# Matmul issue order inside `chunk`, the split-precision projection routine on the tensor engine

A Trainium2 kernel in raw Bass, reviewed for correctness before it was run.

## The reference

~~~python
import jax, jax.numpy as jnp
from jax import lax
import numpy as np
D_MODEL = 2048
BATCH = 1
SEQ = 256
DEPTH = 1
CHUNK = 64
EPS = 1e-6
A_HEADS = 8
A_DK = 128
A_DV = 128
A_CONV = 4
A_QK = A_HEADS * A_DK
A_V = A_HEADS * A_DV
B_HEADS = 4
B_DK = 128
B_DV = 256
B_GATE_RANK = 16
B_GATE_NORM = 16.0
B_QK = B_HEADS * B_DK
B_V = B_HEADS * B_DV
N_GROUPS = 4
EXP_PER_GROUP = 8
N_EXPERTS = N_GROUPS * EXP_PER_GROUP
TOPK_IN_GROUP = 2
D_FF_EXPERT = 512
ROW_BLOCK = 128
IN_SPLITS = (A_QK, A_QK, A_V, A_V, A_HEADS, A_HEADS,
             B_QK, B_QK, B_V, B_V, B_GATE_RANK, D_MODEL, D_MODEL)
IN_COLS = 2 * A_QK + 2 * A_V + 2 * A_HEADS + 2 * B_QK + 2 * B_V + B_GATE_RANK + 2 * D_MODEL
kernel_name = "hybrid_gdn_gla_hiermoe_block"
def _rmsnorm(x, w):
    xf = x.astype(jnp.float32)
    y = xf * lax.rsqrt(jnp.mean(xf * xf, axis=-1, keepdims=True) + EPS)
    return (y * w.astype(jnp.float32)).astype(x.dtype)
def _l2norm(x):
    xf = x.astype(jnp.float32)
    return xf * lax.rsqrt(jnp.sum(xf * xf, axis=-1, keepdims=True) + EPS)
def _split_cols(z):
    idx, acc = [], 0
    for s in IN_SPLITS[:-1]:
        acc += s
        idx.append(acc)
    return jnp.split(z, idx, axis=-1)
def _heads(t, n):
    b, s, _ = t.shape
    return t.reshape(b, s, n, -1).transpose(0, 2, 1, 3)
def _causal_depthwise_conv(x, w):
    k, c = w.shape
    return lax.conv_general_dilated(
        x, w[:, None, :].astype(x.dtype), window_strides=(1,), padding=[(k - 1, 0)],
        dimension_numbers=("NWC", "WIO", "NWC"), feature_group_count=c)
def _gated_delta_rule(q, k, v, beta, g):
    bsz, nh, s, dk = q.shape
    dv = v.shape[-1]
    n, c = s // CHUNK, CHUNK
    f32 = jnp.float32
    q = q.astype(f32).reshape(bsz, nh, n, c, dk) * (dk ** -0.5)
    k = k.astype(f32).reshape(bsz, nh, n, c, dk)
    v = v.astype(f32).reshape(bsz, nh, n, c, dv)
    beta = beta.astype(f32).reshape(bsz, nh, n, c)
    gc = jnp.cumsum(g.astype(f32).reshape(bsz, nh, n, c), axis=-1)
    causal = jnp.tril(jnp.ones((c, c), bool))
    strict = jnp.tril(jnp.ones((c, c), bool), -1)
    decay = jnp.exp(jnp.where(causal, gc[..., :, None] - gc[..., None, :], -jnp.inf))
    kb = k * beta[..., None]
    a_strict = jnp.where(strict, jnp.einsum("bhnid,bhnjd->bhnij", kb, k) * decay, 0.0)
    eye = jnp.eye(c, dtype=f32)
    t_mat = lax.linalg.triangular_solve(eye + a_strict, jnp.broadcast_to(eye, a_strict.shape),
                                        left_side=True, lower=True)
    u = jnp.einsum("bhnij,bhnjd->bhnid", t_mat, v * beta[..., None])
    w = jnp.einsum("bhnij,bhnjd->bhnid", t_mat, kb * jnp.exp(gc)[..., None])
    qk = jnp.einsum("bhnid,bhnjd->bhnij", q, k) * decay
    q_dec = q * jnp.exp(gc)[..., None]
    g_last = gc[..., -1]
    k_dec = k * jnp.exp(g_last[..., None] - gc)[..., None]
    def step(state, xs):
        u_n, w_n, qk_n, qd_n, kd_n, gl_n = xs
        v_new = u_n - jnp.einsum("bhid,bhde->bhie", w_n, state)
        o = jnp.einsum("bhid,bhde->bhie", qd_n, state) + jnp.einsum("bhij,bhje->bhie", qk_n, v_new)
        state = state * jnp.exp(gl_n)[..., None, None] + jnp.einsum("bhid,bhie->bhde", kd_n, v_new)
        return state, o
    xs = tuple(jnp.moveaxis(t, 2, 0) for t in (u, w, qk, q_dec, k_dec, g_last))
    _, o = lax.scan(step, jnp.zeros((bsz, nh, dk, dv), f32), xs)
    return jnp.moveaxis(o, 0, 2).reshape(bsz, nh, s, dv)
def _gla_chunked(q, k, v, gk):
    bsz, nh, s, dk = q.shape
    dv = v.shape[-1]
    n, c = s // CHUNK, CHUNK
    f32 = jnp.float32
    def chunks(t, d):
        return jnp.moveaxis(t.astype(f32).reshape(bsz, nh, n, c, d), 2, 0)
    qs = chunks(q, dk) * (dk ** -0.5)
    ks = chunks(k, dk)
    vs = chunks(v, dv)
    bs = jnp.cumsum(chunks(gk, dk), axis=-2)
    causal = jnp.tril(jnp.ones((c, c), bool))[:, :, None]
    def step(state, xs):
        q_n, k_n, v_n, b_n = xs
        dmat = jnp.exp(jnp.where(causal, b_n[..., :, None, :] - b_n[..., None, :, :], -jnp.inf))
        attn = jnp.sum(q_n[..., :, None, :] * k_n[..., None, :, :] * dmat, axis=-1)
        o = jnp.einsum("bhij,bhje->bhie", attn, v_n) + jnp.einsum("bhid,bhde->bhie", q_n * jnp.exp(b_n), state)
        b_last = b_n[..., -1, :]
        state = state * jnp.exp(b_last)[..., None] + jnp.einsum(
            "bhid,bhie->bhde", k_n * jnp.exp(b_last[..., None, :] - b_n), v_n)
        return state, o
    _, o = lax.scan(step, jnp.zeros((bsz, nh, dk, dv), f32), (qs, ks, vs, bs))
    return jnp.moveaxis(o, 0, 2).reshape(bsz, nh, s, dv)
def _hier_moe(h, w_rg, b_rg, w_re, b_re, w1, w3, w2):
    bsz, s, d = h.shape
    t = bsz * s
    ht = h.reshape(t, d)
    lg = (ht @ w_rg).astype(jnp.float32) + b_rg.astype(jnp.float32)
    pg = jax.nn.softmax(lg, axis=-1)
    p_top, g_idx = lax.top_k(pg, 1)
    le = jnp.einsum("td,dge->tge", ht, w_re).astype(jnp.float32) + b_re.astype(jnp.float32)
    le_sel = jnp.take_along_axis(le, jnp.broadcast_to(g_idx[:, :, None], (t, 1, EXP_PER_GROUP)), axis=1)[:, 0]
    l2, e_idx = lax.top_k(le_sel, TOPK_IN_GROUP)
    gate = jax.nn.softmax(l2, axis=-1) * p_top
    expert = g_idx * EXP_PER_GROUP + e_idx
    n_assign = t * TOPK_IN_GROUP
    e_flat = expert.reshape(-1)
    tok_flat = jnp.repeat(jnp.arange(t, dtype=jnp.int32), TOPK_IN_GROUP)
    w_flat = gate.reshape(-1).astype(h.dtype)
    order = jnp.argsort(e_flat)
    e_s, tok_s, w_s = e_flat[order], tok_flat[order], w_flat[order]
    counts = jnp.bincount(e_flat, length=N_EXPERTS)
    start = jnp.cumsum(counts) - counts
    padded = (counts + ROW_BLOCK - 1) // ROW_BLOCK * ROW_BLOCK
    pad_end = jnp.cumsum(padded)
    pad_start = pad_end - padded
    dest = pad_start[e_s] + jnp.arange(n_assign) - start[e_s]
    n_rows = ((n_assign + ROW_BLOCK - 1) // ROW_BLOCK + N_EXPERTS) * ROW_BLOCK
    row_tok = jnp.zeros((n_rows,), jnp.int32).at[dest].set(tok_s)
    row_w = jnp.zeros((n_rows,), h.dtype).at[dest].set(w_s)
    n_blk = n_rows // ROW_BLOCK
    blk_exp = jnp.minimum(jnp.searchsorted(pad_end, jnp.arange(n_blk) * ROW_BLOCK, side="right"),
                          N_EXPERTS - 1)
    xs = ht[row_tok].reshape(n_blk, ROW_BLOCK, d)
    def expert_rows(args):
        xb, e = args
        return (jax.nn.silu(xb @ w1[e]) * (xb @ w3[e])) @ w2[e]
    yb = lax.map(expert_rows, (xs, blk_exp)).reshape(n_rows, d)
    out = jnp.zeros((t, d), h.dtype).at[row_tok].add(yb * row_w[:, None])
    return out.reshape(bsz, s, d)
def _layer(x, norm_mix, w_in, conv_a, a_log, dt_bias, a_norm, w_gk2, b_gk, b_norm,
           w_oa, w_ob, w_out, norm_ffn, w_rg, b_rg, w_re, b_re, w1, w3, w2):
    bsz, s, _ = x.shape
    h = _rmsnorm(x, norm_mix)
    z = h @ w_in
    aq, ak, av, az, abeta, aalpha, bq, bk, bv, bg, blr, mix_a, mix_b = _split_cols(z)
    qkv = jax.nn.silu(_causal_depthwise_conv(jnp.concatenate([aq, ak, av], axis=-1), conv_a))
    aq, ak, av = jnp.split(qkv, [A_QK, 2 * A_QK], axis=-1)
    beta = jax.nn.sigmoid(abeta.astype(jnp.float32)).transpose(0, 2, 1)
    g = (-jnp.exp(a_log.astype(jnp.float32))
         * jax.nn.softplus(aalpha.astype(jnp.float32) + dt_bias.astype(jnp.float32))).transpose(0, 2, 1)
    oa = _gated_delta_rule(_l2norm(_heads(aq, A_HEADS)), _l2norm(_heads(ak, A_HEADS)),
                           _heads(av, A_HEADS), beta, g).astype(x.dtype)
    oa = _rmsnorm(oa.transpose(0, 2, 1, 3), a_norm) * jax.nn.silu(az.reshape(bsz, s, A_HEADS, A_DV))
    ya = oa.reshape(bsz, s, A_V) @ w_oa
    gk = jax.nn.log_sigmoid((blr @ w_gk2 + b_gk).astype(jnp.float32)) / B_GATE_NORM
    ob = _gla_chunked(_heads(bq, B_HEADS), _heads(bk, B_HEADS), _heads(bv, B_HEADS),
                      _heads(gk, B_HEADS)).astype(x.dtype)
    ob = _rmsnorm(ob.transpose(0, 2, 1, 3), b_norm) * jax.nn.silu(bg.reshape(bsz, s, B_HEADS, B_DV))
    yb = ob.reshape(bsz, s, B_V) @ w_ob
    x = x + (jax.nn.sigmoid(mix_a) * ya + jax.nn.sigmoid(mix_b) * yb) @ w_out
    x = x + _hier_moe(_rmsnorm(x, norm_ffn), w_rg, b_rg, w_re, b_re, w1, w3, w2)
    return x
def setup_inputs(seed: int = 0) -> dict:
    key = jax.random.key(seed)
    ks = jax.random.split(key, 24)
    L, D = DEPTH, D_MODEL
    nrm = jax.random.normal
    dt = jnp.exp(jax.random.uniform(ks[4], (L, A_HEADS)) * (jnp.log(0.1) - jnp.log(0.001)) + jnp.log(0.001))
    return {
        "x": nrm(ks[0], (BATCH, SEQ, D), jnp.float32),
        "norm_mix": 1.0 + 0.01 * nrm(ks[1], (L, D)),
        "w_in": nrm(ks[2], (L, D, IN_COLS)) * D ** -0.5,
        "conv_a": nrm(ks[3], (L, A_CONV, 2 * A_QK + A_V)) * A_CONV ** -0.5,
        "a_log": jnp.log(jax.random.uniform(ks[5], (L, A_HEADS), minval=1.0, maxval=16.0)),
        "dt_bias": dt + jnp.log(-jnp.expm1(-dt)),
        "a_norm": 1.0 + 0.01 * nrm(ks[6], (L, A_DV)),
        "w_gk2": nrm(ks[7], (L, B_GATE_RANK, B_QK)) * B_GATE_RANK ** -0.5,
        "b_gk": 0.1 * nrm(ks[8], (L, B_QK)),
        "b_norm": 1.0 + 0.01 * nrm(ks[9], (L, B_DV)),
        "w_oa": nrm(ks[10], (L, A_V, D)) * A_V ** -0.5,
        "w_ob": nrm(ks[11], (L, B_V, D)) * B_V ** -0.5,
        "w_out": nrm(ks[12], (L, D, D)) * D ** -0.5,
        "norm_ffn": 1.0 + 0.01 * nrm(ks[13], (L, D)),
        "w_rg": nrm(ks[14], (L, D, N_GROUPS)) * D ** -0.5,
        "b_rg": 0.01 * nrm(ks[15], (L, N_GROUPS)),
        "w_re": nrm(ks[16], (L, D, N_GROUPS, EXP_PER_GROUP)) * D ** -0.5,
        "b_re": 0.01 * nrm(ks[17], (L, N_GROUPS, EXP_PER_GROUP)),
        "w1": nrm(ks[18], (L, N_EXPERTS, D, D_FF_EXPERT)) * D ** -0.5,
        "w3": nrm(ks[19], (L, N_EXPERTS, D, D_FF_EXPERT)) * D ** -0.5,
        "w2": nrm(ks[20], (L, N_EXPERTS, D_FF_EXPERT, D)) * D_FF_EXPERT ** -0.5,
        "norm_final": 1.0 + 0.01 * nrm(ks[21], (D,)),
    }
def reference(x, norm_mix, w_in, conv_a, a_log, dt_bias, a_norm, w_gk2, b_gk, b_norm,
              w_oa, w_ob, w_out, norm_ffn, w_rg, b_rg, w_re, b_re, w1, w3, w2, norm_final):
    for l in range(DEPTH):
        x = _layer(x, norm_mix[l], w_in[l], conv_a[l], a_log[l], dt_bias[l], a_norm[l], w_gk2[l],
                   b_gk[l], b_norm[l], w_oa[l], w_ob[l], w_out[l], norm_ffn[l], w_rg[l], b_rg[l],
                   w_re[l], b_re[l], w1[l], w3[l], w2[l])
    return _rmsnorm(x, norm_final)
_drawn_inputs = setup_inputs
def setup_inputs(seed=0):
    import zlib
    import numpy as np
    out = dict(_drawn_inputs(seed))
    spreads = {}
    factors = {'norm_mix': 3.005,
     'a_norm': 8.0,
     'b_norm': 4.419,
     'norm_ffn': 3.853,
     'b_rg': 64.0,
     'b_re': 39.336,
     'norm_final': 30.522}
    for name, (base, spread) in spreads.items():
        noise = np.random.default_rng([zlib.crc32(name.encode()), seed]).standard_normal(out[name].shape)
        drawn = base * np.exp(spread * noise) if base else spread * noise
        out[name] = __import__('jax').numpy.asarray(drawn.astype(out[name].dtype))
    for name, factor in factors.items():
        out[name] = (out[name] * factor).astype(out[name].dtype)
    return out
~~~

## The kernel before

This version passed the check below.

Parts that the change does not touch are left out, as marked.

~~~python
from contextlib import ExitStack
import concourse.bass as bass
from concourse import mybir
F32 = mybir.dt.float32
F32R = mybir.dt.float32r
I32 = mybir.dt.int32
ALU = mybir.AluOpType
ACT = mybir.ActivationFunctionType
AX = mybir.AxisListType
P = 128
D = 2048
SEQ = 256
NM = SEQ // P
KT = D // P
CB = 512
NC = D // CB
HT = KT // 2
SLOT = HT * CB
CT = 4
CHUNK = CT * CB
HALF = D // 2
BCH = KT // CT
EPS = 1e-6
A_HEADS, A_D, TAPS = 8, 128, 4
B_HEADS, B_DK, B_DV, RANK = 4, 128, 256, 16
GATE_NORM = 16.0
GH = 4
NG = A_HEADS // GH
GU = GH * NM
QSCALE = float(A_D) ** -0.5
AQ = A_HEADS * A_D
BQK, BV = B_HEADS * B_DK, B_HEADS * B_DV
C_AQ, C_AK, C_AV, C_AZ = 0, AQ, 2 * AQ, 3 * AQ
C_BETA = 4 * AQ
C_BQ = C_BETA + 2 * A_HEADS
C_BK = C_BQ + BQK
C_BV = C_BK + BQK
C_BG = C_BV + BV
C_LR = C_BG + BV
C_MA = C_LR + RANK
C_MB = C_MA + D
NSM = 2 * A_HEADS + RANK
LEVELS = [1 << i for i in range(7)]
GROUPS, EPG = 4, 8
NE = GROUPS * EPG
FF = 512
FT = FF // P
CAP = 64
PAIRS = NE // 2
NEG = -3.0e38
SMALL = 16 * 12
PRE = 2
BLOCKS = ([("gla", i, C_BQ + CB * i) for i in (2, 3, 0, 1, 4, 5)]
# ... lines 54 to 58 left out
def by_channel(b):
    which, i, _ = BLOCKS[b]
    return (which == "gla" and i < 2) or (which in ("gdn0", "gdn1") and i < 3)
def evicted(b):
    same = sum(by_channel(c) == by_channel(b) for c in range(b + 1))
    return ("zT" if by_channel(b) else "z"), same
Z_BLOCKS = sum(not by_channel(b) for b in range(len(BLOCKS)))
RING_A = 4
NSPLIT = 3
RAW_M = 3
RING_M = 8
MS = 2 * CT * CB
PER_PAIR = 12
UNROLL = 2
EARLY_SLOTS = 5
GLA_STEPS = (["rbc", "small", "cw", "smallT", "blrT", "gc", "gkT", "lv_eye"]
             + [f"lv{b}" for b in LEVELS] + ["kd", "bS", "bo0", "bo1", "obT0", "obT1"])
GDN_STEPS = (["gcb", "ktok", "A", "PT", "vtok", "ssq", "Y1"]
             + [f"{w}{b}" for b in LEVELS[1:] for w in ("Tt", "Y", "dU") if b > 2 or w != "Tt"]
             + ["u0", "wT", "S", "v1", "oi", "o", "oaT"])
STEPS = GLA_STEPS + [f"{s}.{g}" for g in range(NG) for s in GDN_STEPS]
CONV_ORDER = (1, 0, 2)
FIRST_BLOCKS = 2
SPAN_BLOCKS = [7, 4 + PRE, 1 + NC]
SPANS = [
# ... lines 84 to 104 left out
FILL = fillers()
def build(nc, x, norm_mix, w_in, conv_a, a_log, dt_bias, a_norm, w_gk2, b_gk, b_norm, w_oa, w_ob, w_out,
# ... lines 107 to 117 left out
    with ExitStack() as ctx:
        semaphores = {}
        def sem(name):
            if name not in semaphores:
                semaphores[name] = ctx.enter_context(nc.semaphore(name))
            return semaphores[name]
        FREE = 53200
        ARENA = nc.sbuf_base + (-nc.sbuf_base) % 32
        arena = ctx.enter_context(nc.sbuf_tensor("arena", [P, FREE], F32))
        rounds_i = ctx.enter_context(nc.sbuf_tensor("rounds_i", [P, 2], I32))
# ... lines 128 to 136 left out
        OAB = H1 + KT * SEQ
# ... lines 138 to 141 left out
        RM = at
        MIX = 6 * NM * CB + 12840 + 4 * NM * CB
        RA = RM + MIX
# ... lines 145 to 164 left out
        MASKS = at
# ... lines 166 to 216 left out
        TEMPS = at
        LAST = RM + MIX - 4 * NM * CB
# ... lines 219 to 236 left out
        T_ = names
        def zsl(which, i):
# ... lines 239 to 242 left out
            base = {"gla": Z1, "gdn0": Z0, "gdn1": Z1}[which]
            if which != "gla" and i < 3:
                return base[:, i * NM * CB:(i + 1) * NM * CB]
            return base[:, i * NM * CB:(i + 1) * NM * CB].rearrange("p (m n) -> p m n", m=NM)
# ... lines 247 to 292 left out
        MRG = TEMPS + 8192
        tb = arena[:, MRG:MRG + NM * CB].rearrange("p (m n) -> p m n", m=NM)
        tyb = arena[:, MRG + 1024:MRG + 2048].rearrange("p (m n) -> p m n", m=NM)
        psum = ctx.enter_context(nc.psum_tensor("psum", [P, 8 * CB], F32))
# ... lines 297 to 300 left out
        def drained(step):
            base, _, g = step.partition(".")
            g = int(g or 0)
            if base[0] == "Y" and base != "Y1":
                return "Y", 2 * (g * 6 + LEVELS.index(int(base[1:])))
            if base in ("Y1",) or base[:2] == "dU":
# ... lines 307 to 325 left out
        HP = P // 2
        ROWS = (slice(0, HP), slice(HP, P))
# ... lines 328 to 338 left out
        CH_MIX = BCH * len(BLOCKS)
# ... lines 340 to 345 left out
        CH_MERGE = at_chunk
        CHUNKS = CH_MERGE + BCH * NC
# ... lines 348 to 372 left out
        def _(sp):
# ... lines 374 to 408 left out
            def load_pair(pair, n, u, lo, hi):
                for j in range(lo, hi):
                    part, e = divmod(j, 2)
                    v, q = ((w1_v, w3_v, w2_v)[part // 2], part % 2)
                    slot = (PER_PAIR * u + j) % RING_M
                    sp.wait_ge(sem("slotM_free"), n * PER_PAIR + (PER_PAIR * u + j + 1))
# ... lines 415 to 469 left out
        def _(pool):
# ... lines 471 to 483 left out
            def masks(upper):
                for b in LEVELS:
                    i = nc.gpsimd.memset(mask[b], 1.0)
                link(i)
                for part in range(2):
                    for b in LEVELS:
                        mb = P // (2 * b)
                        if upper:
                            base, st = ((-1000, [[-2 * b, mb], [1000, 2], [0, b]]) if part == 0
                                        else (b - 1, [[2 * b, mb], [0, 2], [0, b]]))
                        else:
                            base, st = ((-b, [[-2 * b, mb], [-1000, 2], [0, b]]) if part == 0
                                        else (2 * b - 1, [[2 * b, mb], [0, 2], [0, b]]))
                        v = mask[b].rearrange("p (m s r) -> p m s r", s=2, r=b)
                        i = nc.gpsimd.affine_select(out=v, in_=v, compare_op=ALU.is_ge, fill=0.0, base=base,
                                                    pattern=st, channel_multiplier=1 - 2 * part)
                    link(i)
                for b in LEVELS[:-1]:
# ... lines 502 to 624 left out
            for k in range(2):
                cs = slice(k * CB, (k + 1) * CB)
                for m in range(NM):
                    pool.wait_ge(sem("xadd"), more_rounds * (8 * PAIRS) + (8 * PAIRS + 2 * k + m + 1))
                    nc.gpsimd.tensor_tensor(xn[:, m, cs], x1[:, m, cs], nfin[:, cs], ALU.mult)\
                        .then_inc(sem("pool_end"), 1)
            for m in range(NM):
# ... lines 632 to 635 left out
        def _(act):
# ... lines 637 to 641 left out
            def evac(b):
# ... lines 643 to 646 left out
                if b == 0:
                    wait(act, ("rstd", 1))
                if which == "gateA" and i == 0:
                    wait(act, ("oaT", 1))
                dst = zsl(which, i)
# ... lines 652 to 917 left out
        def _(dve):
# ... lines 919 to 948 left out
            def evac(b):
# ... lines 950 to 952 left out
                dve.wait_ge(sem("chunk"), BCH * (b + 1))
                if which == "gdn1" and i == 0:
                    wait(dve, ("obT", 2))
                dst, scale = zsl(which, i), rbc
# ... lines 957 to 1011 left out
            for u in range(GU):
                sl = slice(u * P, (u + 1) * P)
                i = nc.vector.tensor_tensor_scan(T_["bT"][:, sl], ones, T_["bE"][:, sl], 0.0, ALU.mult, ALU.add)
            link(i)
# ... lines 1016 to 1099 left out
            for g in range(NG):
                s = f".{g}"
                Zb = Z0 if g == 0 else Z1
                c = [Zb[:, i * 1024:(i + 1) * 1024] for i in range(3)]
                hs_g = slice(g * GH, (g + 1) * GH)
                def per_unit(t):
                    return mh(t)[:, :, hs_g].rearrange("p n h -> p h n").unsqueeze(3).to_broadcast([P, GH, NM, P])
# ... lines 1107 to 1225 left out
            for j, (c, a_at, b_at, end) in enumerate(MERGE):
                cs = slice(c * CB, (c + 1) * CB)
                if j == 0:
                    dve.wait_ge(sem("z"), Z_BLOCKS)
                sp_.follow(b_at)
                dve.wait_ge(sem("chunk"), b_at)
                for m in range(NM):
                    i = stt(gateA[:, m, cs], gateA[:, m, cs], 1.0, bank(2 + m), ALU.add, ALU.mult)
                i.then_inc(sem("gya"), 1)
                sp_.follow(end)
# ... lines 1236 to 1245 left out
                dve.wait_ge(sem("gya"), j + 1)
                tt(gateA[:, :, cs], gateA[:, :, cs], tyb, ALU.add).then_inc(sem("merged"), 1)
                dve.wait_ge(sem("merged"), j + 1)
                if j:
# ... lines 1250 to 1252 left out
            for c in range(NC):
                cs = slice(c * CB, (c + 1) * CB)
                sp_.follow(CH_MERGE + BCH * (c + 1))
                for m in range(NM):
                    if c == NC - 1 and m == 0:
                        wait(dve, ("first_part", 1))
                    else:
                        dve.wait_ge(sem("chunk"), CH_MERGE + BCH * (c + 1))
                    if c == 0 and m == 0:
                        dve.wait_ge(sem("x_back"), 16 * NM)
                    tt(x1[:, m, cs], bank(2 * (c % 2) + m), x1[:, m, cs], ALU.add).then_inc(sem("x1"), 1)
            nc.vector.memset(rt["restart_g"], 1.0)
            above = rt["above"].rearrange("p (m e j) -> p m e j", m=NM, e=2)
# ... lines 1266 to 1268 left out
            link(nc.vector.memset(rt["restart_e"].rearrange("p (s e) -> p s e", e=EPG)[:, :, 0:1], 0.0))
            dve.wait_ge(sem("sq2"), NM * NC)
            nc.vector.reduce_sum(ss2, ssp.rearrange("p (m c) -> p m c", m=NM), axis=AX.X).then_inc(sem("ss2"), 1)
            dve.wait_ge(sem("small_in"), SMALL)
            dve.wait_ge(sem("logits"), NC)
            R = GROUPS + NE
            lp = [bank(6 + m, R) for m in range(NM)]
            def m_(t):
                return t.rearrange("p (m c) -> p m c", m=NM)
            def mge(t):
                return t.rearrange("p (m g e) -> p m g e", m=NM, g=GROUPS)
            def over_e(t):
                return m_(t).unsqueeze(3).to_broadcast([P, NM, GROUPS, EPG])
            def gathered(n, b):
                dve.wait_ge(sem("gath"), n * 4 + (b + 5))
                tt(xeT[:, 4 * b:4 * b + 4, :], bank(2 + b % 2).rearrange("p (k s) -> p k s", k=4),
                   nffn[:, 4 * b:4 * b + 4].unsqueeze(2).to_broadcast([P, 4, P]), ALU.mult).then_inc(sem("xe"), 1)
            scan = nc.vector.tensor_tensor_scan
            lg = m_(rt["l"])[:, :, 0:GROUPS]
            le = m_(rt["l"])[:, :, GROUPS:R].rearrange("p m (g e) -> p m g e", g=GROUPS)
            wait(dve, ("rstd2", 1))
            for m in range(NM):
                i = stt(m_(rt["l"])[:, m, :], lp[m], rstd2[:, m:m + 1], bias, ALU.mult, ALU.add)
            link(i)
            l0 = le[:, :, 0, :]
            nc.vector.reduce_max(rt["gm"], lg, axis=AX.X)
            tt(above[:, :, :, 0:EPG], l0.unsqueeze(2).to_broadcast([P, NM, 2, EPG]),
               l0[:, :, 0:2].unsqueeze(3).to_broadcast([P, NM, 2, EPG]), ALU.is_gt)
            link(tt(above[:, :, 1, EPG:EPG + 1], l0[:, :, 0:1], l0[:, :, 1:2], ALU.is_equal))
            tt(rt["in0"], lg[:, :, 0], rt["gm"], ALU.is_ge)
            link(nc.vector.reduce_sum(m_(rt["count"]), above, axis=AX.X))
            stt(m_(rt["M0"]), m_(rt["count"]), 2.0, rt["in0"].unsqueeze(2).to_broadcast([P, NM, 2]), ALU.is_lt,
                ALU.mult).then_inc(sem("M0"), 1)
            link(nc.vector.tensor_reduce(m_(rt["m1"]), le, AX.X, ALU.max))
            gm = rt["gm"].unsqueeze(2).to_broadcast([P, NM, GROUPS])
            tt(m_(rt["d"]), lg, gm, ALU.subtract).then_inc(sem("r_diff"), 1)
            tt(m_(rt["eqg"]), lg, gm, ALU.is_equal)
            link(tt(mge(rt["eq1"]), le, over_e(rt["m1"]), ALU.is_equal))
            def slots(t):
                return t.unsqueeze(3).to_broadcast([P, NM, 2, CAP])
            dve.wait_ge(sem("ranks0"), 1)
            dve.wait_ge(sem("M0"), 1)
            link(tt(rt["pos0"], bank(5, 2 * NM), rt["M0"], ALU.mult))
            tt(sel.rearrange("p (m e s) -> p m e s", m=NM, e=2),
               iota.unsqueeze(1).unsqueeze(1).to_broadcast([P, NM, 2, CAP]), slots(m_(rt["pos0"])), ALU.is_equal)\
                .then_inc(sem("first_sel"), 1)
            scan(rt["cumg"], rt["restart_g"], rt["eqg"], 0.0, ALU.mult, ALU.add)
            link(scan(rt["cum1"], rt["restart_e"], rt["eq1"], 0.0, ALU.mult, ALU.add))
            stt(rt["fg"], rt["cumg"], 1.0, rt["eqg"], ALU.is_le, ALU.mult)
            link(stt(rt["f1"], rt["cum1"], 1.0, rt["eq1"], ALU.is_le, ALU.mult))
            link(stt(mge(rt["ls2"]), mge(rt["f1"]), NEG, le, ALU.mult, ALU.add))
            link(nc.vector.tensor_reduce(m_(rt["m2"]), mge(rt["ls2"]), AX.X, ALU.max))
            tt(rt["dm"], rt["m2"], rt["m1"], ALU.subtract).then_inc(sem("r_diff"), 1)
            gathered(0, 0)
            link(tt(mge(rt["eq2"]), mge(rt["ls2"]), over_e(rt["m2"]), ALU.is_equal))
            link(scan(rt["cum2"], rt["restart_e"], rt["eq2"], 0.0, ALU.mult, ALU.add))
            link(stt(rt["f2"], rt["cum2"], 1.0, rt["eq2"], ALU.is_le, ALU.mult))
            link(tt(rt["ls2"], rt["f1"], rt["f2"], ALU.add))
            tt(mge(Mt), mge(rt["ls2"]), over_e(rt["fg"]), ALU.mult).then_inc(sem("Mt"), 1)
            gathered(0, 1)
            dve.wait_ge(sem("r_exp"), 1)
            nc.vector.reduce_sum(rt["den"], m_(rt["ed"]), axis=AX.X)
            dve.wait_ge(sem("r_exp"), 2)
            link(ts(rt["s2"], rt["e2"], 1.0, None, ALU.add))
            link(tt(m_(rt["s2"]), m_(rt["s2"]), rt["den"].unsqueeze(2).to_broadcast([P, NM, GROUPS]), ALU.mult))
            link(nc.vector.reciprocal(rt["r2"], rt["s2"]))
            link(stt(rt["w1"], rt["r2"], 0.5, rt["fg"], ALU.mult, ALU.mult))
            dve.wait_ge(sem("ranks"), 1)
            dve.wait_ge(sem("Mt"), 1)
            link(tt(pos, bank(1, NM * NE), Mt, ALU.mult))
            pm, wm = m_(pos)[:, :, 0:2], m_(Wt)[:, :, 0:2]
            link(tt(rt["w2"], rt["w1"], rt["e2"], ALU.mult))
            tt(mge(rt["wa"]), mge(rt["f1"]), over_e(rt["w1"]), ALU.mult)
            link(tt(mge(rt["f2"]), mge(rt["f2"]), over_e(rt["w2"]), ALU.mult))
            link(tt(Wt, rt["wa"], rt["f2"], ALU.add))
            dve.wait_ge(sem("first_sel"), 1)
            tt(selg.rearrange("p (m e s) -> p m e s", m=NM, e=2), sel.rearrange("p (m e s) -> p m e s", m=NM, e=2),
               slots(wm), ALU.mult).then_inc(sem("first_sel"), 1)
            ts(pm, pm, float(-CAP), None, ALU.add)
            dve.wait_ge(sem("ranks"), 2)
            link(nc.vector.reduce_max(rt["mx"], bank(4, NE), axis=AX.X))
            ts(rt["c1"], rt["mx"], float(CAP), None, ALU.is_gt)
            ts(rt["c2"], rt["mx"], float(2 * CAP), None, ALU.is_gt)
            link(ts(rt["c3"], rt["mx"], float(3 * CAP), 1.0, ALU.is_gt, ALU.add))
            link(tt(rt["c1"], rt["c1"], rt["c2"], ALU.add))
            stt(rounds_i[:, 1:2], rt["c3"], -1.0, rt["c1"], ALU.add, ALU.add)
            tt(rounds_i[:, 0:1], rt["c1"], rt["c3"], ALU.add).then_inc(sem("rounds_ready"), 1)
            dve.wait_ge(sem("rounds_ready"), 1)
            nc.vector.memset(ssq4[:, :, NC:NC + 1], EPS)
            more_rounds = dve.value_load(rounds_i[0:1, 1:2], min_val=0, max_val=SEQ // CAP - 1)
            def expert_pair(n, u, more):
                dve.wait_ge(sem("hth"), n + 1)
                stt(hid, hid, 1.0, bank(0), ALU.add, ALU.mult).then_inc(sem("hs"), 1)
                dve.wait_ge(sem("hs"), n + 1)
                dve.wait_ge(sem("slotM_free"), n * PER_PAIR + 2 * RING_M)
                tt(hid, hid, bank(1), ALU.mult).then_inc(sem("hid"), 1)
                if more:
                    gathered(n + 1, 0)
                    gathered(n + 1, 1)
                def low_part(k):
                    dve.wait_ge(sem("yev"), n * NC + k + 1)
                    stt(y_lo[k], bank(4 + k), rt["gate"][:, u:u + 1], y_hi[k].bitcast(F32), ALU.mult,
                        ALU.subtract).then_inc(sem("ylo"), 1)
                def add(k):
                    for m in range(NM):
                        dve.wait_ge(sem("cmb"), n * 8 + (2 * k + m + 1))
                        tt(x1[:, m, k * CB:(k + 1) * CB], x1[:, m, k * CB:(k + 1) * CB],
                           bank((4 if more else 0) + 2 * (k % 2) + m), ALU.add).then_inc(sem("xadd"), 1)
                low_part(0)
                low_part(1)
                if more:
                    low_part(2)
                    low_part(3)
                    gathered(n + 1, 2)
                    add(0)
                    add(1)
                    gathered(n + 1, 3)
                else:
                    add(0)
                    add(1)
                    low_part(2)
                    low_part(3)
                add(2)
                add(3)
            for b in range(2, 4):
                gathered(0, b)
            with dve.Fori(0, more_rounds * (PAIRS // UNROLL) + (PAIRS // UNROLL - 1)) as i:
                for u in range(UNROLL):
                    expert_pair(i * UNROLL + u, u, True)
            expert_pair(more_rounds * PAIRS + (PAIRS - 2), 0, True)
            expert_pair(more_rounds * PAIRS + (PAIRS - 1), 1, False)
            for m in range(NM):
                dve.wait_ge(sem("ss3"), NM * NC - 1 + m)
                nc.vector.reduce_sum(ss2[:, m:m + 1], ssq4[:, m], axis=AX.X).then_inc(sem("dve_end"), 1)
            for m in range(NM):
                wait(dve, ("pool_end", 2 * NM + m + 1))
                stt(x1[:, m, HALF:D], x1[:, m, HALF:D], rstd2[:, m:m + 1], nfin[:, HALF:D], ALU.mult, ALU.mult)\
                    .then_inc(sem("y_hi"), 1)
        @block.tensor
        def _(pe):
            mm, tr = nc.tensor.matmul, nc.tensor.transpose
            def done(step, ins):
                ins.then_inc(sem(full(step)[0]), 1)
            def open_pair(step):
                i = STEPS.index(step)
                if i >= 2:
                    wait(pe, drained(STEPS[i - 2]))
            def chunk(x, m_banks, lhs, k0, start, stop, rows0=False):
                pe.wait_ge(sem("w_lo"), x + 1)
                wh, wl = w_hi[x % NSPLIT], w_lo[x % RING_A]
                for m in range(NM):
                    for k in range(CT):
                        cs, ms = slice(k * CB, (k + 1) * CB), slice(m * P, (m + 1) * P)
                        mm(m_banks[m], lhs[0][:, k0 + k, ms], wh[:, cs], start=(start and k == 0), stop=False)
                        mm(m_banks[m], lhs[0][:, k0 + k, ms], wl[:, cs], start=False, stop=False)
                        i = mm(m_banks[m], lhs[1][:, k0 + k, ms], wh[:, cs], start=False,
                               stop=(stop and k == CT - 1))
                    if rows0 and m == 0:
                        i.then_inc(sem("first_part"), 1)
                i.then_inc(sem("chunk"), 1)
            def chunk_by_channel(x, b, h):
                pe.wait_ge(sem("w_lo"), x + 1)
                wh, wl = w_hi[x % NSPLIT], w_lo[x % RING_A]
                banks = psum[:, 2 * (b % 2) * CB:(2 * (b % 2) + 2) * CB]
                for k in range(CT):
                    for head in range(GH):
                        o = banks[:, head * SEQ:(head + 1) * SEQ]
                        cs = slice(k * CB + head * P, k * CB + (head + 1) * P)
                        first = h == 0 and k == 0 and head % 2 == 0
                        last = h == BCH - 1 and k == CT - 1 and head % 2 == 1
                        mm(o, wh[:, cs], hTh[:, h * CT + k, :], start=first, stop=False)
                        mm(o, wh[:, cs], hTl[:, h * CT + k, :], start=False, stop=False)
                        i = mm(o, wl[:, cs], hTh[:, h * CT + k, :], start=False, stop=last)
                i.then_inc(sem("chunk"), 1)
            def project(x):
                b, h = divmod(x, BCH)
                if h == 0 and b >= 2:
                    wait(pe, evicted(b - 2))
                if by_channel(b):
                    return chunk_by_channel(x, b, h)
                chunk(x, (bank(2 * (b % 2)), bank(2 * (b % 2) + 1)), (hTh, hTl), h * CT, h == 0, h == BCH - 1)
            def fill(step):
                for x in FILL[step]:
                    project(x)
            def keep_running(times):
                for _ in range(times):
                    tr(bank(0)[:, 0:P], ident, ident)
            pe.wait_ge(sem("ident"), 1)
            keep_running(18)
            for m in range(NM):
                pe.wait_ge(sem(f"x_in{m}"), 16)
                for i in range(8):
                    for k in range(2):
                        j = tr(bank(i)[:, (k * NM + m) * P:(k * NM + m + 1) * P], xs0[:, m, 2 * i + k::KT], ident)
                    if m == NM - 1:
                        j.then_inc(sem("xTp"), 1)
            for half in range(2):
                for m in range(NM):
                    if half == 0:
                        wait(pe, ("hTl", m + 1))
                    if m == 0:
                        wait(pe, ("w_lo", 1) if half else ("first_half", 2))
                    for k in (2 * half, 2 * half + 1):
                        cs, ms = slice(k * CB, (k + 1) * CB), slice(m * P, (m + 1) * P)
                        mm(bank(m), hTh[:, k, ms], w_hi[0][:, cs], start=(k == 0), stop=False)
                        mm(bank(m), hTh[:, k, ms], w_lo[0][:, cs], start=False, stop=False)
                        i = mm(bank(m), hTl[:, k, ms], w_hi[0][:, cs], start=False, stop=False)
            i.then_inc(sem("chunk"), 1)
            for x in range(1, FIRST_BLOCKS * BCH):
                if x < BCH:
                    wait(pe, ("hTl", 2 * x + 2))
                project(x)
            wait(pe, ("rdiag", 1))
            done("rbc", mm(pair("rbc")[:, 0:SEQ], ones, rdiag, start=True, stop=True))
            fill("rbc")
            wait(pe, ("small_split", 2))
            sh, sl_ = [t.rearrange("p (k c) -> p k c", k=KT) for t in small_w]
            for k in range(KT):
                o = pair("small")[0:NSM, 0:SEQ]
                mm(o, sh[:, k, :], hTh[:, k, :], start=(k == 0), stop=False)
                mm(o, sl_[:, k, :], hTh[:, k, :], start=False, stop=False)
                i = mm(o, sh[:, k, :], hTl[:, k, :], start=False, stop=(k == KT - 1))
            done("small", i)
            fill("small")
            open_pair("cw")
            pe.wait_ge(sem("small_in"), SMALL)
            for j in range(3 * A_HEADS):
                i = tr(pair("cw")[:, j * TAPS:(j + 1) * TAPS], convw[:, j * P:(j + 1) * P], ident[0:TAPS, 0:TAPS])
            done("cw", i)
            fill("cw")
            wait(pe, ("small_t", 1))
            for m in range(NM):
                i = tr(pair("smallT")[:, m * NSM:(m + 1) * NSM], T_["bo"][0:NSM, m * P:(m + 1) * P],
                       ident[0:NSM, 0:NSM])
            done("smallT", i)
            fill("smallT")
            open_pair("blrT")
            wait(pe, ("zs", 1))
            for m in range(NM):
                i = tr(pair("blrT")[0:RANK, m * P:(m + 1) * P], zs3[:, m, 2 * A_HEADS:NSM], ident)
            done("blrT", i)
            fill("blrT")
            open_pair("gc")
            pe.wait_ge(sem("pool_setup"), 1)
            wait(pe, ("gdec", 1))
            mm(pair("gc")[:, 0:half16], upT, gdec, start=True, stop=True)
            done("gc", mm(pair("gc")[:, half16:2 * half16], ones, gdec, start=True, stop=True))
            fill("gc")
            open_pair("gkT")
            pe.wait_ge(sem("small_in"), SMALL)
            wait(pe, ("blrT", 1))
            for h in range(B_HEADS):
                i = mm(pair("gkT")[:, h * SEQ:(h + 1) * SEQ], T_["wgk2"][0:RANK, h * P:(h + 1) * P],
                       T_["blrT"][0:RANK, :], start=True, stop=True)
            done("gkT", i)
            fill("gkT")
            open_pair("lv_eye")
            wait(pe, evicted(3))
            for u in range(GU):
                sl = slice(u * P, (u + 1) * P)
                for r in range(2):
                    part = slice(u * P + r * HP, u * P + (r + 1) * HP)
                    i = mm(block_of(pair("lv_eye"), u, r), T_["bkT"][:, part], T_["bqT"][:, part], start=True, stop=True)
            done("lv_eye", i)
            fill("lv_eye")
            qm, km = Z1[:, 0:1024], Z1[:, 1024:2048]
            for j, b in enumerate(LEVELS):
                st = f"lv{b}"
                open_pair(st)
                pe.wait_ge(sem("qkm"), j + 1)
                for u in range(GU):
                    sl = slice(u * P, (u + 1) * P)
                    if b == LEVELS[-1]:
                        i = mm(lower(pair(st), u), km[:, u * P:u * P + HP], qm[:, u * P + HP:(u + 1) * P], start=True,
                               stop=True)
                    else:
                        for r in range(2):
                            part = slice(u * P + r * HP, u * P + (r + 1) * HP)
                            i = mm(block_of(pair(st), u, r), km[:, part], qm[:, part], start=True, stop=True)
                done(st, i)
                fill(st)
            open_pair("kd")
            wait(pe, ("edges", 2))
            for h in range(B_HEADS):
                i = tr(pair("kd")[:, h * P:(h + 1) * P], T_["kdT"][:, h * P:(h + 1) * P], ident)
            done("kd", i)
            fill("kd")
            def vrow(n, h):
                return zsl("gla", 2 + h // 2)[:, n, (h % 2) * B_DV:(h % 2 + 1) * B_DV]
            open_pair("bS")
            wait(pe, ("kdtok", 1))
            wait(pe, evicted(1))
            for h in range(B_HEADS):
                i = mm(pair("bS")[:, h * B_DV:(h + 1) * B_DV], T_["kdtok"][:, h * P:(h + 1) * P], vrow(0, h),
                       start=True, stop=True)
            done("bS", i)
            fill("bS")
            wait(pe, ("attn", len(LEVELS)))
            for n in range(NM):
                st = f"bo{n}"
                open_pair(st)
                if n:
                    wait(pe, ("bS", 1))
                for h in range(B_HEADS):
                    u = h * NM + n
                    sl = slice(u * P, (u + 1) * P)
                    o = pair(st)[:, h * B_DV:(h + 1) * B_DV]
                    i = mm(o, T_["attn"][:, sl], vrow(n, h), start=True, stop=(n == 0))
                    if n:
# ... lines 1578 to 1591 left out
            for g in range(NG):
# ... lines 1593 to 1595 left out
                def per_u(step, f, us=range(GU)):
                    for u in us:
                        i = f(u, slice(u * P, (u + 1) * P))
                    done(step + s, i)
                    fill(step + s)
# ... lines 1601 to 1628 left out
                for j, b in enumerate(LEVELS[1:]):
                    last = b == LEVELS[-1]
                    L = T_["gB"] if (j + 1) % 2 == 0 else T_["L1"]
# ... lines 1632 to 1666 left out
                def per_head(step, f):
                    open_pair(step + s)
                    o = pair(step + s)
                    for h in range(GH):
                        i = f(o[:, h * P:(h + 1) * P], slice(h * P, (h + 1) * P), slice((2 * h) * P, (2 * h + 1) * P),
                              slice((2 * h + 1) * P, (2 * h + 2) * P))
                    done(step + s, i)
                    fill(step + s)
# ... lines 1675 to 1680 left out
                o = pair("v1" + s)
                heads = [(slice(h * P, (h + 1) * P), slice((2 * h + 1) * P, (2 * h + 2) * P)) for h in range(GH)]
                for hh, u1 in heads:
                    mm(o[:, hh], T_["U"][:, u1], v[:, u1], start=(hh.start == 0), stop=False)
# ... lines 1685 to 1730 left out
            R = GROUPS + NE
# ... lines 1732 to 1751 left out
            def route(c):
                wait(pe, ("wr", 1))
                wait(pe, ("x1T", c + 1))
                for m in range(NM):
                    if c == NC - 1:
                        wait(pe, ("x1T", c + m + 1))
                    for k in range(CT):
                        i = mm(bank(6 + m, R), x1c[c % 2][:, k, m * P:(m + 1) * P],
                               wr[:, CT * c + k, :], start=(c == 0 and k == 0), stop=(c == NC - 1 and k == CT - 1))
                i.then_inc(sem("logits"), 1)
            for c in range(NC):
# ... lines 1763 to 1768 left out
                for h, (k_block, *_) in enumerate(MERGE):
# ... lines 1770 to 1773 left out
                    chunk(x, (bank(2 * (c % 2)), bank(2 * (c % 2) + 1)), (hTh, hTl), k_block * CT, h == 0,
                          h == BCH - 1, rows0=(x == CHUNKS - 1))
                    x += 1
                    if c and h == 1:
                        transpose_x1(c - 1)
                    if c and h == 2:
                        route(c - 1)
            assert x == CHUNKS
# ... lines 1782 to 1810 left out
            def weights_in(n):
                if isinstance(n, int) and n == 0:
                    wait(pe, ("first_sel", 2))
                else:
# ... lines 1815 to 1821 left out
            def last_down(n, u, arrived):
                def combine(k):
                    pe.wait_ge(sem("ylo"), n * NC + (k + 1))
                    for m in range(NM):
                        j = 2 * k + m
                        if j >= 4:
                            pe.wait_ge(sem("xadd"), n * 8 + (j + 5))
                        ms = slice(m * P, (m + 1) * P)
                        mm(bank(j % 4), comb[u][:, ms], y_hi[k], start=True, stop=False)
                        mm(bank(j % 4), comb[u][:, ms], y_lo[k], start=False, stop=True).then_inc(sem("cmb"), 1)
                for piece in range(4):
                    half, tp = divmod(piece, 2)
# ... lines 1834 to 1837 left out
                    for t in range(2):
                        if piece == 3 and t:
                            wait(pe, ("w2_tail2", 32))
                        for k in range(2):
                            for e in range(2):
                                i = mm(bank(4 + 2 * half + k)[e * CAP:(e + 1) * CAP, :],
                                       aT[:, (2 * tp + t) * P + e * CAP:(2 * tp + t) * P + (e + 1) * CAP],
                                       src[e][:, tp * D + t * HALF + k * CB:tp * D + t * HALF + (k + 1) * CB],
                                       start=(tp == 0 and t == 0), stop=(tp == 1 and t == 1))
                            if tp == 1 and t == 1 and k == 0:
                                i.then_inc(sem("down"), 1)
                    if tp:
# ... lines 1850 to 1853 left out
            def expert_pair(n, it, u, more, first=False):
# ... lines 1855 to 1860 left out
                for w in range(2):
# ... lines 1862 to 1865 left out
                    for q in range(4):
                        if first and w == 0:
                            pe.wait_ge(sem("xe"), q + 1)
                            if q == 1:
# ... lines 1870 to 1872 left out
                        if q % 2 == 0:
                            src = arrived(4 * w + q)
                        elif w and q == 3 and not more:
                            wait(pe, ("part_in", 48))
                        for k in range(CT * q, CT * q + CT):
# ... lines 1878 to 1902 left out
                for t in range(FT):
                    if t % 2 == 0:
                        src = arrived(8 + t)
                    for k in range(NC):
                        for e in range(2):
                            i = mm(bank(4 + k)[e * CAP:(e + 1) * CAP, :],
                                   aT[:, t * P + e * CAP:t * P + (e + 1) * CAP],
                                   src[e][:, (t % 2) * D + k * CB:(t % 2) * D + (k + 1) * CB],
                                   start=(t == 0), stop=(t == FT - 1))
                        if t == FT - 1 and k < NC - 1:
                            i.then_inc(sem("down"), 1)
                    if t % 2:
                        i.then_inc(sem("slotM_free"), 2)
                for k in range(NC):
# ... lines 1917 to 1920 left out
                    for m in range(NM):
                        if k >= 2:
                            pe.wait_ge(sem("xadd"), n * 8 + (8 + 2 * (k - 2) + m + 1))
                        ms = slice(m * P, (m + 1) * P)
                        mm(bank(4 + 2 * (k % 2) + m), comb[u][:, ms], y_hi[k], start=True, stop=False)
                        mm(bank(4 + 2 * (k % 2) + m), comb[u][:, ms], y_lo[k], start=False, stop=True)\
                            .then_inc(sem("cmb"), 1)
            wait(pe, ("first_sel", 1))
# ... lines 1929 to 1940 left out
_INS = ["x", "norm_mix", "w_in", "conv_a", "a_log", "dt_bias", "a_norm", "w_gk2", "b_gk", "b_norm", "w_oa", "w_ob",
        "w_out", "norm_ffn", "w_rg", "b_rg", "w_re", "b_re", "w1", "w3", "w2", "norm_final"]
def kernel(**inputs):
# ... lines 1944 to 1949 left out
    for name in _INS:
        a = _np.ascontiguousarray(inputs[name])
        arrays[f"in_{name}"] = a
        args.append(nc.dram_tensor(f"in_{name}", a.shape, _mybir.dt.from_np(a.dtype), kind="ExternalInput").ap())
    args.append(nc.dram_tensor("out_y", (1, SEQ, D), _mybir.dt.float32, kind="ExternalOutput").ap())
# ... lines 1955 to 1958 left out
~~~

## The change

The routine multiplies one streamed weight chunk (high and low parts) by the high and low parts of the activations for both 128-row tiles. The new order walks k, then the three split products, then the two row tiles, so consecutive matmuls use the same moving weight slice and alternate between two PSUM banks. The final chunk keeps the row-tile-outer order, so that `first_part` can release the first row tile early. Flags and operands move into a helper, `product`, which both orders share.

~~~diff
--- before.py
+++ after.py
@@ -1415,17 +1415,25 @@
                     wait(pe, drained(STEPS[i - 2]))
             def chunk(x, m_banks, lhs, k0, start, stop, rows0=False):
                 pe.wait_ge(sem("w_lo"), x + 1)
                 wh, wl = w_hi[x % NSPLIT], w_lo[x % RING_A]
-                for m in range(NM):
+                def product(m, k, part, w):
+                    cs, ms = slice(k * CB, (k + 1) * CB), slice(m * P, (m + 1) * P)
+                    return mm(m_banks[m], lhs[part][:, k0 + k, ms], w[:, cs],
+                              start=(start and k == 0 and part == 0 and w is wh), stop=(stop and k == CT - 1 and part == 1))
+                parts = ((0, wh), (0, wl), (1, wh))
+                if rows0:
+                    for m in range(NM):
+                        for k in range(CT):
+                            for part, w in parts:
+                                i = product(m, k, part, w)
+                        if m == 0:
+                            i.then_inc(sem("first_part"), 1)
+                else:
                     for k in range(CT):
-                        cs, ms = slice(k * CB, (k + 1) * CB), slice(m * P, (m + 1) * P)
-                        mm(m_banks[m], lhs[0][:, k0 + k, ms], wh[:, cs], start=(start and k == 0), stop=False)
-                        mm(m_banks[m], lhs[0][:, k0 + k, ms], wl[:, cs], start=False, stop=False)
-                        i = mm(m_banks[m], lhs[1][:, k0 + k, ms], wh[:, cs], start=False,
-                               stop=(stop and k == CT - 1))
-                    if rows0 and m == 0:
-                        i.then_inc(sem("first_part"), 1)
+                        for part, w in parts:
+                            for m in range(NM):
+                                i = product(m, k, part, w)
                 i.then_inc(sem("chunk"), 1)
             def chunk_by_channel(x, b, h):
                 pe.wait_ge(sem("w_lo"), x + 1)
                 wh, wl = w_hi[x % NSPLIT], w_lo[x % RING_A]
~~~

## The check

The check is the build for the chip, then a run in the instruction-level simulator with its race detector on. The run must end, and the outputs must be finite and agree with the reference within bounds. The ways it can end:

A. it passes
B. a data race: two accesses to the same memory (SBUF, PSUM or DRAM) that nothing orders, a PSUM bank conflict among them
C. a semaphore race: a wait that different increments can meet, or an increment or clear that is not ordered with a wait and can change what the wait sees
D. deadlock or hang: instructions wait on each other for ever, whether the build finds the cycle, the simulator stops, or the run times out
E. NaN or inf turns up in an output or on the way
F. wrong values: finite, but they differ from the reference by more than the check allows
G. a read of memory that was never written or still holds another tile's data, or an access out of bounds
H. the build refuses the kernel: no space, an operand or instruction that the hardware rules do not allow, or a check of the builder such as low-precision accumulation
I. the chip stops the program with an error

## The review, before the run

**PSUM accumulation flags (riskiest).** The old code set start only on the hi·hi product at k = 0 of each m. `product` computes `start and k == 0 and part == 0 and w is wh`. `parts = ((0, wh), (0, wl), (1, wh))` holds the same object as the closure's `wh`, so the identity test is true for entry 0. It is false for entry 1, and entry 2 is excluded by `part == 0`. Each m therefore gets exactly one start per block, ahead of every other write to its bank. Stop falls on `part == 1` at k = CT-1, as before.

**Two open groups.** Both groups are now open in alternation. By the Trainium skill's PSUM page, a first matmul clears written-bits over its own 2 KiB bank and the quadrants it writes. CB is 512 fp32, which is one full bank. The visible callers pass `bank(2 * (b % 2))` with `+ 1`, or the same form in c. The start for m = 1, now issued right after the first product of m = 0, clears a different bank. The opening hand-written chunk already interleaves bank(0) and bank(1) through its half/m loops, so neither build nor simulator objects to this. Callers in omitted lines could use other banks, but DVE's merge read `bank(2 + m)` also separates the row tiles by bank.

**Bank reuse.** m = 1 is now first written at matmul 2 rather than matmul 13. `chunk` never had a wait between row tiles, so the waits before the call had to cover both banks already. `project` does `wait(pe, evicted(b - 2))` at h == 0. In the merge, `gya` is incremented on the m = 1 `stt`, so it covers both banks. For w_out the wait is in omitted lines, but it precedes the call and so orders both row tiles as it did before.

**Early read of the last chunk.** DVE takes `wait(dve, ("first_part", 1))` only for c = 3, m = 0 and reads bank 2. PE passes `rows0=(x == CHUNKS - 1)`. In that branch all 12 matmuls of m = 0 finish before the increment, and the m = 1 matmuls touch only bank 3. Interleaving here would have made that read race with PE, but the old nest is kept. The increment happens once and the wait is for 1.

**`chunk` semaphore.** There is one increment per call, on the last matmul issued: k = CT-1, part 1, m = 1. Both branches end there. TensorE matmuls complete in program order, so the increment covers both banks. In the rows0 branch `first_part` and `chunk` sit on different instructions. Totals are unchanged: 24 matmuls and one `chunk` increment per call.

**Operands.** `pe.wait_ge(sem("w_lo"), x + 1)` still precedes every read. Ring slots `x % NSPLIT` and `x % RING_A` are read only within the call, so a release keyed on `chunk` stays valid. For early chunks, `("hTl", 2 * x + 2)` covers both row tiles before the call, so reading m = 1 sooner is ordered. Activation index `k0 + k`, slice `ms` and weight slice `cs` are the old ones.

**Numerics.** For each bank, the sequence over k of hi·hi, hi·lo, lo·hi is unchanged. Each element's accumulation order is identical, so results should match bit for bit.

**Scope and Python.** `product` is called immediately, so no late-binding fault arises. `i` is assigned on both branches. Shapes and dtypes are those the build accepted before.

**Deadlock.** No wait was added, moved or dropped, and no increment depends on a later one.

The place that deserves the least trust is the omitted w_out wait before `chunk`, for bank reuse when c ≥ 2. It would have had to be wrong already, because no wait separated the row tiles in the passing version.

Chances: A 95%, B 2%, C 0.5%, D 0.5%, E 0.3%, F 1%, G 0.3%, H 0.3%, I 0.1%.

Forecast: A.

## The result

The version passed the check. It also gave the right result on a Trainium2 chip.

## Why

The change reorders the 24 matmuls of every call of `chunk` but the last, and moves their flags into `product`. It adds, removes and moves no wait. The version passed the check and gave the right result on the chip, so what remains is to show which lines keep it right.

**Start flags.** Each row tile needs exactly one start per block, and it must come before every other product in its bank. `product` sets it with `start and k == 0 and part == 0 and w is wh`.
- With `parts = ((0, wh), (0, wl), (1, wh))` that is true once for m = 0 and once for m = 1, at matmuls 1 and 2 of a call made with `start` true. Block 0 gets its starts from the hand-written opening chunk instead.
- Without `w is wh`, the `(0, wl)` product at k = 0 would start too and overwrite the first product.
- Without `part == 0`, the `(1, wh)` product would overwrite the two before it.
- A start given to the first matmul of the call alone would leave the second bank accumulating on the earlier block.

On a chip, all three slips should give finite wrong sums. None was run.

**Two groups open at once.** The Trainium skill's PSUM page says that a starting matmul clears the written-bits of its own 2 KiB bank in the quadrants it writes. CB is 512 fp32 values, so `bank(2 * (b % 2))` and `bank(2 * (b % 2) + 1)` are separate banks and neither start touches the other group. This overlap is not new. In the old nest the m = 0 group also stayed open until the last chunk of the block, while m = 1 started 12 matmuls later. Both row tiles in one bank would have broken either order.

**Earlier first write to the second bank.** In a call the m = 1 bank is now written at matmul 2 instead of 13. No wait ever stood between the row tiles, so the wait ahead of the call has to cover both banks, as `wait(pe, evicted(b - 2))` stands ahead of the h == 0 call. A wait that covered only the m = 0 bank would already have left the old order unordered. The waits before the merge and `w_out` calls are in lines left out. For those the passing runs decide, not the code printed.

**The last chunk.** For c = 3, m = 0 the Vector engine waits for `("first_part", 1)` and then reads bank 2.
- `rows0=(x == CHUNKS - 1)` selects the branch with the old nest. The increment sits on the twelfth matmul, the last one into bank 2, and the remaining twelve write bank 3.
- The m = 1 read waits for `chunk` to reach `CH_MERGE + BCH * (c + 1)`, which the final increment supplies.
- An increment placed before the last m = 0 product would have let the read overtake the matmuls. No increment at all would have left the Vector engine waiting for ever. Neither was run.

**The `chunk` count.** Both branches leave `i` on the matmul with k = 3, part 1, m = 1, the last one issued. There is one increment per call, and it covers both banks because TensorE matmuls complete in program order. On any earlier matmul it could have released a reader of bank m = 1, or the refill of a weight slot, too soon.

**Numerics.** In each bank the order over k is still high·high, high·low, low·high. Every element is added in the old order, so no rounding should change. The run shows agreement within bounds; bit equality was not shown.

The evidence does not settle whether the new order is faster, since no timing is given.

## On a chip

The chip run gave the right result, which closes the question for that run. The written-bits that a kernel inherits from the one before it do no harm in this kernel. This rests on the Trainium skill's PSUM page, which says that the bits persist between kernels, and on the code, which starts each bank's group afresh.

## The review in hindsight

The forecast was right. The step that decided it was evaluating the start condition over the three entries of `parts`, together with the remark that "`chunk` never had a wait between row tiles". The first closes the flags. The second shows that the waits ahead of the call already had to serve both banks.

Two statements need a note. "Both groups are now open in alternation" is right, since the alternation within a call is new, but the overlap itself is not: the old nest already held both groups open across the four chunks of a block.

"Interleaving here would have made that read race with PE" is too strong. Interleaved, the last m = 0 product would be matmul 23 of 24, and an increment there would still order the read, only late. The race needs an earlier increment.

The review also offered `gya` as what protects the merge banks, though the tensor engine's wait on it is not in the printed lines. None of this altered the forecast.

## What to carry to other kernels

When a loop over output tiles moves inside the loops over k and split products, evaluate the start condition for each product, and check that in every bank and quadrant the accumulation, or those open together there, have one start, before their other writes there. Check that tiles whose groups are open together and each have their own start sit in different banks or quadrants, since a start clears written-bits for its whole bank in the quadrants it writes. Then find each increment that signals a partial result and confirm that it still sits on the last matmul into the memory its waiter reads, or on a later matmul. Confirm too that the waits ahead of the nest cover every tile, because the later tiles are now written almost at once.
